# A change to a kernel

A Trainium2 kernel in Tile. Each change is traced through the code before it is run; then its result is given, and at the end why.

## The inputs

From the reference program:

~~~python
D_MODEL = 1024
BATCH = 1
SEQ = 2048
DEPTH = 1
CTX_LEN = 256
GRID_W = 64
ATT_HEADS = 8
ATT_KV_HEADS = 2
ATT_GROUP = ATT_HEADS // ATT_KV_HEADS
ATT_HEAD_DIM = 64
ATT_WIDTH = ATT_HEADS * ATT_HEAD_DIM
ATT_KV_WIDTH = ATT_KV_HEADS * ATT_HEAD_DIM
AXIS_DIM = ATT_HEAD_DIM // 2
ROPE_THETA = 10000.0
Q_BLOCK = 128
HG_HEADS = 4
HG_HEAD_DIM = 128
HG_WIDTH = HG_HEADS * HG_HEAD_DIM
MIX_WIDTH = ATT_WIDTH + HG_WIDTH
CHUNK = 64
D_FF = ((8 * D_MODEL // 3 + 255) // 256) * 256
EPS = 1e-6
IN_SIZES = (ATT_WIDTH, ATT_KV_WIDTH, ATT_KV_WIDTH, HG_WIDTH, HG_WIDTH, HG_WIDTH, HG_WIDTH, HG_WIDTH)
IN_COLS = sum(IN_SIZES)
IN_SPLIT_IDX = tuple(int(v) for v in np.cumsum(IN_SIZES)[:-1])
kernel_name = "hymba_gqa_hgrn2_prefix_dit_block"
_drawn_inputs = setup_inputs
def setup_inputs(seed: int = 0) -> dict:
    key = jax.random.key(seed)
    ks = jax.random.split(key, 17)
    nrm = lambda k, shape, s: jax.random.normal(k, shape, jnp.float32) * s
    return {
        "x": nrm(ks[0], (BATCH, SEQ, D_MODEL), 1.0),
        "c": nrm(ks[1], (BATCH, D_MODEL), 1.0),
        "ctx": nrm(ks[2], (BATCH, CTX_LEN, D_MODEL), 1.0),
        "c_ctx": nrm(ks[3], (D_MODEL,), 1.0),
        "w_mod": nrm(ks[4], (DEPTH, D_MODEL, 6 * D_MODEL), 0.5 * D_MODEL ** -0.5),
        "b_mod": nrm(ks[5], (DEPTH, 6 * D_MODEL), 0.02),
        "g_norm1": 1.0 + nrm(ks[6], (DEPTH, D_MODEL), 0.02),
        "w_in": nrm(ks[7], (DEPTH, D_MODEL, IN_COLS), D_MODEL ** -0.5),
        "g_q": 1.0 + nrm(ks[8], (DEPTH, ATT_HEAD_DIM), 0.02),
        "g_k": 1.0 + nrm(ks[9], (DEPTH, ATT_HEAD_DIM), 0.02),
        "lb_raw": nrm(ks[10], (DEPTH + 1, 2, HG_WIDTH), 0.5),
        "g_hg": 1.0 + nrm(ks[11], (DEPTH, HG_HEAD_DIM), 0.02),
        "w_out": nrm(ks[12], (DEPTH, MIX_WIDTH, D_MODEL), MIX_WIDTH ** -0.5),
        "g_norm2": 1.0 + nrm(ks[13], (DEPTH, D_MODEL), 0.02),
        "w_gu": nrm(ks[14], (DEPTH, D_MODEL, 2 * D_FF), D_MODEL ** -0.5),
        "w_down": nrm(ks[15], (DEPTH, D_FF, D_MODEL), D_FF ** -0.5),
        "g_final": 1.0 + nrm(ks[16], (D_MODEL,), 0.02),
    }
def setup_inputs(seed=0):
    import zlib
    import numpy as np
    out = dict(_drawn_inputs(seed))
    spreads = {}
    factors = {'ctx': 8.0,
     'c_ctx': 7.014,
     'g_norm1': 8.0,
     'g_q': 8.0,
     'g_k': 8.0,
     'lb_raw': 8.0,
     'g_hg': 8.0,
     'g_norm2': 8.0,
     'g_final': 2.861}
    for name, (base, spread) in spreads.items():
        noise = np.random.default_rng([zlib.crc32(name.encode()), seed]).standard_normal(out[name].shape)
        drawn = base * np.exp(spread * noise) if base else spread * noise
        out[name] = __import__('jax').numpy.asarray(drawn.astype(out[name].dtype))
    for name, factor in factors.items():
        out[name] = (out[name] * factor).astype(out[name].dtype)
    return out
~~~

## The kernel

This version passes the check below. Parts that the changes do not touch are left out, as marked.

~~~python
from contextlib import ExitStack
import numpy as np
import concourse.bass as bass
import concourse.tile as tile
from concourse import mybir
from concourse._compat import with_exitstack
F32 = mybir.dt.float32
F32R = mybir.dt.float32r
I32 = mybir.dt.int32
AF = mybir.ActivationFunctionType
ALU = mybir.AluOpType
AX = mybir.AxisListType
P = 128
D = 1024
KT = D // P
T = 2048
NC_TOK = 256
NTOK = T + NC_TOK
# ... lines 19 to 22 left out
NCH = T // P
QSCALE = 128 ** -0.5
ASCALE = 64 ** -0.5
QE = 2
# ... lines 27 to 53 left out
def block_kernel(ctx: ExitStack, tc: tile.TileContext, a: dict, out: bass.AP, dbg=None):
    nc = tc.nc
    PSUM = bass.MemoryType.PSUM
    f32v = lambda t: t.bitcast(F32)
    def pool(stack, name, bufs=1, space=None, side=None):
        kw = dict(name=name, bufs=bufs, reuse_waits="tile", side=side)
        if space is not None:
            kw["space"] = space
        return stack.enter_context(tc.tile_pool(**kw))
    def dram(name, shape):
        return tc.dram_tile(list(shape), F32, name=name)
    modrow = dram("s_mod", [2, 6 * D])
    s_hq = [dram(f"s_hq{h}", [P, T]) for h in range(NH)]
    s_f = [dram(f"s_f{h}", [P, NTOK * 2]) for h in range(NH)]
    s_i = [dram(f"s_i{j}", [NTOK, 256]) for j in range(2)]
    s_g = [dram(f"s_g{j}", [T, 256]) for j in range(2)]
    s_qraw = dram("s_qraw", [2, T, 256])
    s_kraw = dram("s_kraw", [NTOK, P])
# ... lines 72 to 78 stand in the diff
    NHF = NFF // 2
    s_hid = [{n: dram(f"s_hid{j}{n}", [NHF, P, 512]) for n in LEFT} for j in range(2)]
    s_wt = {n: dram(f"s_w{n}", [NHF, P, 512]) for n in RIGHT}
    cst = pool(ctx, "cst")
    identr = cst.tile([P, P], F32R, name="identr")
    ident = f32v(identr)
    with ExitStack() as st:
        ident0 = pool(st, "id0").tile([P, P], F32, name="ident0")
        nc.sync.dma_start(ident0, a["k_ident"])
        nc.vector.tensor_copy(identr, ident0)
    mhalf = cst.tile([P, 8], F32, name="mhalf")
    nc.gpsimd.memset(mhalf, -0.5)
    modc = cst.tile([P, 6, KT], F32, name="modc")
    gcol = cst.tile([P, 2, KT], F32, name="gcol")
    lbc = cst.tile([P, 2, 8], F32, name="lbc")
    def rstd_from(sp, ss, n, width, name, eng=None):
        ms = sp.tile([P, width], F32, tag="ms", name=f"ms_{name}")
        (eng or nc.vector).tensor_scalar(ms, ss, 1.0 / n, EPS, op0=ALU.mult, op1=ALU.add)
# ... lines 97 to 99 left out
    ones = cst.tile([P, 1], F32, name="ones")
    nc.gpsimd.memset(ones, 1.0)
# ... lines 102 to 104 left out
    def columns(sp, ps, name, srcs, dst, tag="rw"):
        n = sum(v.shape[0] for v in srcs)
        rw = sp.tile([P, 512], F32, tag=tag, name=f"rw_{name}", **({"bufs": QE} if tag == "qe" else {}))[:32, :P]
        o = 0
        for v in srcs:
            nc.sync.dma_start(rw[o:o + v.shape[0]], v)
            o += v.shape[0]
        pt = ps.tile([P, 512], F32, tag="t", name=f"pt_{name}")
        nc.tensor.transpose(pt[:, :n], rw[:n], ident[:n, :n])
        nc.vector.tensor_copy(dst, pt[:, :n])
    with ExitStack() as st:
        wmp = pool(st, "wmp", 8)
        sm = pool(st, "sm0", 2)
        ps_m = pool(st, "ps_m", 1, PSUM)
        ps_t = pool(st, "ps_t0", 2, PSUM)
        cc = sm.tile([P, KT, 2], F32, name="cc", bufs=1)
# ... lines 121 to 124 left out
        bcol = sm.tile([P, 2 * KT], F32, name="bcol", bufs=1)
        columns(sm, ps_t, "b", [a["b_mod"][0, :2 * D].rearrange("(k p) -> k p", p=P)], bcol)
        for j in range(8):
            wm = wmp.tile([P, KT, 256], F32, tag="wm", name=f"wm{j}")
            nc.sync.dma_start(wm, w_mod_r[:, :, j * 256:(j + 1) * 256])
            if j in DVE_MOD:
                for r in range(2):
                    acc = sm.tile([P, 256], F32, tag="acc", name=f"acc{j}{r}")
                    nc.vector.tensor_scalar(acc, wm[:, 0, :], sc[:, 0, r:r + 1], None, op0=ALU.mult)
                    for k in range(1, KT):
                        nc.vector.scalar_tensor_tensor(acc, wm[:, k, :], sc[:, k, r:r + 1], acc,
                                                       op0=ALU.mult, op1=ALU.add)
                    for i in range(2):
                        nc.tensor.matmul(pcol[:, 2 * j + i, r:r + 1], acc[:, i * P:(i + 1) * P], ones,
# ... lines 139 to 144 left out
            bm = sm.tile([2, 256], F32, tag="bm2", name=f"bm2{j}")
            nc.vector.tensor_copy(bm, pm[:2, :256])
            for i in range(2):
                nc.tensor.transpose(pcol[:, 2 * j + i, :], bm[:, i * P:(i + 1) * P], ident[:2, :2])
        columns(sm, ps_t, "g", [a["g_norm1"][0].rearrange("(k p) -> k p", p=P),
                                a["g_norm2"][0].rearrange("(k p) -> k p", p=P)],
                gcol.rearrange("p a k -> p (a k)"))
        for r in range(2):
            for which in range(2):
                ks = slice(which * KT, (which + 1) * KT)
                nc.vector.tensor_tensor(modc[:, 2 * r + 1 - which, :], pcol[:, ks, r], bcol[:, ks],
                                        op=ALU.add)
        for v in (0, 2):
            nc.vector.scalar_tensor_tensor(modc[:, v, :], modc[:, v, :], 1.0, gcol[:, 0, :],
                                           op0=ALU.add, op1=ALU.mult)
        lr = sm.tile([P, 2, 8], F32, name="lr", bufs=1)
        columns(sm, ps_t, "lb", [a["lb_raw"][l].rearrange("d (h p) -> (d h) p", p=P) for l in range(2)],
                lr.rearrange("p a k -> p (a k)"))
        lm = sm.tile([P, 8], F32, name="lm", bufs=1)
        nc.vector.tensor_tensor(lm, lr[:, 0, :], lr[:, 1, :], op=ALU.max)
        for l in range(2):
            nc.vector.tensor_tensor(lr[:, l, :], lr[:, l, :], lm, op=ALU.subtract)
        nc.scalar.activation(lr, lr, AF.Exp)
        nc.vector.tensor_tensor(lm, lr[:, 0, :], lr[:, 1, :], op=ALU.add)
        nc.vector.reciprocal(lm, lm)
        for l in range(2):
            nc.vector.tensor_tensor(lbc[:, l, :], lr[:, l, :], lm, op=ALU.mult)
    with ExitStack() as st:
        wst_p = pool(st, "wst", 1, side="right")
        w_pools = [pool(st, "wA", 1), pool(st, "wB", 1, side="right")]
        hTp = pool(st, "hT")
        ev = pool(st, "ev", NEV)
        sm = pool(st, "sm", 4)
# ... lines 178 to 182 left out
        xpp = pool(xp, "xp", 4, side="right")
        xp2 = pool(xp, "xp2", 1, side="right")
        ps_mm = pool(st, "ps_mm", 4, PSUM)
        nchunk = [0]
        def load_w(pieces):
# ... lines 188 to 198 left out
            nc.scalar.activation(wh, ws, AF.Copy)
            if i < 2:
                for q in range(4):
                    ks = slice(2 * q, 2 * q + 2)
                    (nc.vector if q % 2 else nc.gpsimd).tensor_tensor(
                        wl[:, ks, :], ws[:, ks, :], f32v(wh[:, ks, :]), op=ALU.subtract)
            else:
                nc.gpsimd.tensor_tensor(wl, ws, f32v(wh), op=ALU.subtract)
            return wh, wl
        first = []
        with ExitStack() as p1:
            ps_x = pool(p1, "ps_x", 4, PSUM)
            xh = pool(p1, "xh", 2)
            for gr in list(range(1, NTOK // 256)) + [0]:
                if gr == 0:
                    xp.close()
                    hTc = pool(st, "hTc", side="right")
                    hT[0] = [hTc.tile([P, KT, 256], F32R, name=f"hT{w}0") for w in "hl"]
                    xp2 = pool(p1, "xp3", 2, side="right")
                src = a["ctx"][0] if gr == 0 else a["x"][0, (gr - 1) * 256:gr * 256]
# ... lines 219 to 221 left out
                for j in range(2):
                    xt = (xpp if gr else xp2).tile([P, D], F32, tag="xt", name=f"xt{gr}_{j}")
                    nc.sync.dma_start(xt, src[j * P:(j + 1) * P, :])
# ... lines 225 to 228 left out
                    ss = sm.tile([P, 1], F32, tag="ss", name=f"ss{gr}_{j}")
                    nc.scalar.activation(jk, xt, AF.Square, accum_out=ss)
                    rs = rstd_from(sm, ss, D, 1, f"x{gr}_{j}")
                    nc.vector.tensor_scalar(xt, xt, rs, None, op0=ALU.mult)
# ... lines 233 to 238 left out
                for kk in range(KT // 2):
                    pt = ps_x.tile([P, 512], F32, tag="t", name=f"xT{gr}_{kk}")
                    for i in range(2):
                        for j, xt in enumerate(xs):
                            k = 2 * kk + i
                            nc.tensor.transpose(pt[:, i * 256 + j * P:i * 256 + (j + 1) * P],
                                                xt[:, k * P:(k + 1) * P], ident)
                    hh = xh.tile([P, 512], F32, tag="h", name=f"h{gr}_{kk}")
                    for i in range(2):
                        k = 2 * kk + i
                        cs = slice(i * 256, (i + 1) * 256)
                        if kk == 1:
                            nc.scalar.activation(hh[:, cs], pt[:, cs], AF.Identity,
# ... lines 252 to 326 left out
        def tiles_of(ctx_too):
            t = 0
            for b, n in enumerate(sizes):
# ... lines 330 to 333 left out
        def jobs_i(c, w):
            for b, j, t in tiles_of(True):
# ... lines 336 to 338 left out
                nc.scalar.activation(e[:, :256], pm[:, :256], AF.Copy)
                nc.sync.dma_start(s_i[c][t * P:(t + 1) * P, :], e[:, :256])
                yield
        def jobs_g(c, w):
            for b, j, t in tiles_of(False):
# ... lines 344 to 348 left out
                nc.vector.tensor_tensor(e3, e3, ghg[:, None, :].to_broadcast([P, 2, P]), op=ALU.mult)
                nc.sync.dma_start(s_g[c][(t - 2) * P:(t - 1) * P, :], e[:, :256])
                yield
        def jobs_q(c, w):
            for b, j, t in tiles_of(False):
# ... lines 354 to 356 left out
                nc.scalar.activation(e[:, :256], pm[:, :256], AF.Copy)
                nc.sync.dma_start(s_qraw[c, (t - 2) * P:(t - 1) * P, :], e[:, :256])
                yield
        def jobs_kv(_, w):
            tiles = list(tiles_of(True))
            for b, j, t in tiles[2:] + tiles[:2]:
# ... lines 363 to 365 left out
                nc.scalar.activation(e, pm[:, :256], AF.Copy)
# ... lines 367 to 369 left out
        def qk_side(t, c):
# ... lines 371 to 377 left out
            src = s_qraw[c, lt * P:(lt + 1) * P, :] if isq else s_kraw[t * P:(t + 1) * P, :]
            nc.sync.dma_start(raw, src)
            if lt is not None:
                cs = sm.tile([P, 2, 64], F32, tag="cs", name=f"cs{name}", bufs=2)
# ... lines 382 to 385 left out
            ss = sm.tile([P, 4], F32, tag="ss4", name=f"ss{name}")
            nc.vector.tensor_reduce(ss[:, :nh], hv(e[:, :n]), axis=AX.X, op=ALU.add)
            rs = rstd_from(sm, ss[:, :nh], 64, nh, f"q{name}")
            yield
            x = hv(e[:, :n])
            nc.vector.tensor_tensor(x, hv(raw), rs[:, :, None].to_broadcast([P, nh, 64]), op=ALU.mult)
            nc.vector.tensor_tensor(x, x, gqk[:, 0 if isq else 1, None, :].to_broadcast([P, nh, 64]),
                                    op=ALU.mult)
            if lt is not None:
# ... lines 395 to 398 left out
                for g in range(2):
                    for s in range(2):
                        nc.vector.tensor_tensor(
                            y5[:, :, g, s, :], x5[:, :, g, 1 - s, :],
                            sn[:, g, s, :][:, None, :].to_broadcast([P, nh, 16]), op=ALU.mult)
                yield
                nc.gpsimd.tensor_tensor(x, x, cs[:, 0, None, :].to_broadcast([P, nh, 64]), op=ALU.mult)
                nc.vector.tensor_tensor(x, x, y, op=ALU.add)
            yield
            if isq:
                sk = qp.tile([P, 512], F32R, tag="sk", name=f"s{name}", bufs=SK)
                nc.scalar.activation(sk[:, n:], e[:, :n], AF.Copy)
                nc.vector.tensor_tensor(sk[:, :n], e[:, :n], f32v(sk[:, n:]), op=ALU.subtract)
                for _ in range(LAG):
                    yield
                pt = ps_q.tile([P, 512], F32R, tag="pq", name=f"p{name}")
                for i in range(4):
                    half, pr = i // 2, i % 2
                    o = (1 - half) * n + pr * P
                    nc.tensor.transpose(pt[:, i * P:(i + 1) * P], sk[:, o:o + P], identr)
                nc.scalar.activation(sk, f32v(pt), AF.Copy)
                for hh in range(2):
                    nc.sync.dma_start(s_q[c][lt, :, :, hh, :].rearrange("a d x -> d a x"),
                                      f32v(sk[hh * 64:(hh + 1) * 64, :]).rearrange("d (a x) -> d a x", a=2))
                yield
            else:
                sf = qp.tile([P, 512], F32R, tag="sk", name=f"s{name}", bufs=SK)
                sk = sf[:, :256].rearrange("p (g s d) -> p g s d", g=2, s=2)
                nc.scalar.activation(sk[:, :, 0, :], x, AF.Copy)
                nc.vector.tensor_tensor(sk[:, :, 1, :], x, f32v(sk[:, :, 0, :]), op=ALU.subtract)
                for _ in range(LAG):
                    yield
                pt = ps_q.tile([P, 512], F32R, tag="pq", name=f"p{name}")
                for g in range(2):
                    nc.tensor.transpose(pt[:, g * P:(g + 1) * P], sk[:, g].rearrange("p a d -> p (a d)"),
                                        identr)
                nc.scalar.activation(sf[:, :256], f32v(pt[:, :256]), AF.Copy)
                for g in range(2):
                    nc.sync.dma_start(s_k[g][:, t * P:(t + 1) * P], f32v(sf[:, g * P:(g + 1) * P]))
                yield
        side = []
# ... lines 440 to 442 left out
        def pump(n):
            if mqueue and next(mqueue[0], 0) == 0:
                mqueue.pop(0)
            since[0] += 1
            if side and len(active) < n and since[0] >= SP:
                active.append(side.pop(0))
# ... lines 449 to 469 left out
        side += [qk_side(t, None) for t in range(NTOK // P)]
        order = ExitStack()
        order.enter_context(tc.manual_schedule(engines={mybir.EngineType.PE}))
        for i in range(2, len(steps)):
            f, c, _ = steps[i]
            wn = None
            if i in (3, 4):
                side += [qk_side(t + 2, c0) for t in range(NCH) for c0 in (i - 3,)]
# ... lines 478 to 480 left out
            if i == len(steps) - 2:
# ... lines 482 to 484 left out
                nc.vector.scalar_tensor_tensor(modc[:, 4, :], modc[:, 4, :], 1.0, gcol[:, 1, :],
                                               op0=ALU.add, op1=ALU.mult)
            for n, _ in enumerate(f(c, w)):
                if n == 1 and i + 1 < len(steps):
                    wn = load_w(steps[i + 1][2])
                if n >= 2:
                    pump(PUMP)
                    if f in (jobs_hq, jobs_f):
                        pump(PUMP)
            w = wn
        while side or active or mqueue:
            pump(PUMP)
        order.close()
    with ExitStack() as st:
# ... lines 499 to 505 stand in the diff
        hst = ExitStack()
        ps_mx = pool(hst, "ps_mx", 1, PSUM)
        ps_h = pool(hst, "ps_h", 2, PSUM)
        hc = pool(hst, "hc")
        up = pool(hst, "up", 1)
        hp = pool(hst, "hp", 1)
        kp = pool(hst, "kp", 6)
        smh = pool(hst, "smh", 4)
        mask = hc.tile([P, 7, P], I32, name="mask")
        for lv in range(7):
            mf = up.tile([P, P], F32, tag="kt", name=f"mf{lv}", bufs=3)
            nc.sync.dma_start(mf, a["k_mask"][:, lv, :])
            nc.vector.tensor_copy(mask[:, lv, :], mf)
        class Unit:
# ... lines 520 to 534 left out
            def prepare(self):
                h, u, n, F = self.h, self.u, self.n, self.F
                M = up.tile([P, 512], F32, tag="M", name=f"M{h}{u}_0", bufs=4)
                C = up.tile([P, 512], F32, tag="C", name=f"C{h}{u}_0", bufs=4)
# ... lines 539 to 543 left out
                self.M, self.C, self.T = M, C, F
                if u:
                    self.A = kp.tile([P, 512], F32, tag="A", name=f"A{h}{u}", bufs=6)
                    self.Q = kp.tile([P, 2, 512], F32, tag="Q", name=f"Q{h}{u}", bufs=6)
                    self.kk = up.tile([P, 512], F32, tag="o", name=f"kk{h}{u}", bufs=2)
                    nc.gpsimd.tensor_tensor(self.kk, M, C, op=ALU.add)
                    for d in range(2):
                        getattr(nc, QI).tensor_tensor(self.Q[:, 1 - d, :], self.q, F[:, :, d], op=ALU.mult)
            def diagonal(self):
                pa = ps_h.tile([P, 512], F32, tag="h", name=f"pd{self.h}{self.u}")
                for c in range(self.nch):
                    cs = slice(c * P, (c + 1) * P)
                    nc.tensor.matmul(pa[:, cs], self.kk[:, cs], self.q[:, cs], start=True, stop=True)
                nc.scalar.activation(self.A, pa, AF.Copy)
# ... lines 558 to 568 left out
            def level(self, pa=None):
                h, u, n, lv, M, C, Tt = self.h, self.u, self.n, self.lv, self.M, self.C, self.T
                hs = 1 << lv
                nb = n // hs
                if u:
                    nc.vector.copy_predicated(
                        self.A.rearrange("p (c i t) -> p c i t", i=2, t=64),
                        mask[:, lv].rearrange("p (i t) -> p i t", t=64)[:, None].to_broadcast([P, 4, 2, 64]),
                        pa.rearrange("p (c t) -> p c t", t=64)[:, :, None, :].to_broadcast([P, 4, 2, 64]))
# ... lines 578 to 581 left out
                if nb >= 4:
                    nc.gpsimd.tensor_tensor(strided(M2[:], 0, odim), strided(M[:], 0, odim),
                                            strided(Tt[:], 2, [[8, g4], [3, 2], [0, hs]]), op=ALU.mult)
                    idim = [[4 * hs, g4], [hs, 2], [1, hs]]
                    nc.gpsimd.tensor_tensor(strided(C2[:], hs, idim), strided(M[:], hs, idim),
                                            strided(Tt[:], 1, [[8, g4], [5, 2], [0, hs]]), op=ALU.mult)
                    cdim = [[4 * hs, g4], [1, 2 * hs]]
                    nc.scalar.activation(strided(M2[:], hs, cdim), strided(C[:], hs, cdim), AF.Copy)
                    nc.scalar.activation(strided(C2[:], 0, odim), strided(C[:], 0, odim), AF.Copy)
                if u:
# ... lines 592 to 594 left out
                    nc.gpsimd.tensor_tensor(Q4[:, 1, :, 1, :], Q4[:, 1, :, 1, :],
                                            T3[:, :, 0, 0][:, :, None].to_broadcast(sh), op=ALU.mult)
                    nc.gpsimd.tensor_tensor(Q4[:, 0, :, 0, :], Q4[:, 0, :, 0, :],
                                            T3[:, :, 1, 1][:, :, None].to_broadcast(sh), op=ALU.mult)
                T2 = up.tile([P, nb // 2, 2], F32, tag=f"T{lv}", name=f"T{h}{u}_{lv}",
                             bufs=8 if lv == 6 else 2)
                nc.vector.tensor_reduce(T2, Tt[:, :nb, :].rearrange("p (j s) d -> p j d s", s=2),
                                        axis=AX.X, op=ALU.mult)
                self.M, self.C, self.T = M2, C2, T2
                self.lv += 1
            def keys(self, d):
                h, u = self.h, self.u
                pk = ps_h.tile([P, 512], F32, tag="h", name=f"pk{h}{u}{d}")
                for c in range(self.nch):
                    src = (self.M, self.C)[(c + d) % 2]
                    nc.tensor.transpose(pk[:, c * P:(c + 1) * P], src[:, c * P:(c + 1) * P], ident)
                kt = kp.tile([P, 512], F32, tag="kb", name=f"kb{h}{u}", bufs=5) if d else \
                    up.tile([P, 512], F32, tag="kt", name=f"kt{h}{u}", bufs=3)
                nc.scalar.activation(kt[:, :self.n], pk[:, :self.n], AF.Copy)
                self.kt[d] = kt
            def forward(self, V, S):
                ps = ps_h.tile([P, 512], F32, tag="h", name=f"psf{self.h}{self.u}")
                for c in range(self.nch):
                    nc.tensor.matmul(ps[:, c * P:(c + 1) * P], self.kt[0][:, c * P:(c + 1) * P],
                                     V[:, self.t0 // P + c, :], start=True, stop=True)
                for c in range(self.nch):
                    g = self.t0 // P + c
                    if g == 0:
                        nc.vector.tensor_copy(S[:, 1, :], ps[:, :P])
                    else:
                        nc.vector.scalar_tensor_tensor(S[:, g + 1, :], S[:, g, :], self.T[:, c, 0:1],
                                                       ps[:, c * P:(c + 1) * P], op0=ALU.mult, op1=ALU.add)
            def backward(self, V):
                ps = ps_h.tile([P, 512], F32, tag="h", name=f"psb{self.h}{self.u}")
                for c in range(self.nch):
                    nc.tensor.matmul(ps[:, c * P:(c + 1) * P], self.kt[1][:, c * P:(c + 1) * P],
                                     V[:, self.t0 // P + c, :], start=True, stop=True)
                return ps.rearrange("p (c v) -> p c v", v=P)
        class Readout:
# ... lines 634 to 636 left out
            def context(self):
                ps = self.ctx.backward(self.V)
                c = smh.tile([P, P], F32, tag="Sc", name=f"Sc{self.h}", bufs=2)
                nc.scalar.activation(c, ps[:, 0, :], AF.Copy)
                self.state(15, ps[:, 1, :], self.ctx.T[:, 0, 1:2], c)
            def state(self, g, x, coef, add):
                t = self.states[g] = smh.tile([P, P], F32, tag="Sb", name=f"Sb{self.h}_{g}", bufs=8)
                nc.vector.scalar_tensor_tensor(t, x, coef, add, op0=ALU.mult, op1=ALU.add)
            def chain(self, u):
                ps = self.units[u].backward(self.V)
                for c in range(3, -1, -1):
                    g = (u - 1) * 4 + c
                    if g:
                        self.state(g - 1, self.states[g], self.units[u].T[:, c, 1:2], ps[:, c, :])
            def output(self, u):
                h, A, Q = self.h, self.units[u].A, self.units[u].Q
                po = self.po = ps_h.tile([P, 512], F32, tag="h", name=f"po{h}{u}")
                for c in range(3, -1, -1):
                    g = (u - 1) * 4 + c
                    cs = slice(c * P, (c + 1) * P)
                    nc.tensor.matmul(po[:, cs], A[:, cs], self.V[:, g + 2, :], start=True, stop=False)
                    nc.tensor.matmul(po[:, cs], Q[:, 1, cs], self.S[:, g + 2, :], start=False, stop=False)
                    nc.tensor.matmul(po[:, cs], Q[:, 0, cs], self.states.pop(g), start=False, stop=True)
                o = self.o = up.tile([P, 512], F32, tag="o", name=f"o{h}{u}", bufs=2)
                nc.scalar.activation(o, po, AF.Square)
                ss = smh.tile([P, 4], F32, tag="ss4", name=f"sso{h}{u}")
                nc.vector.tensor_reduce(ss, o.rearrange("p (c v) -> p c v", v=P), axis=AX.X, op=ALU.add)
                self.rs = rstd_from(smh, ss, P / QSCALE ** 2, 4, f"o{h}{u}", nc.gpsimd)
                nc.gpsimd.tensor_scalar(self.rs, self.rs, QSCALE, None, op0=ALU.mult)
# ... lines 666 to 668 left out
            def store(self, u):
                o3 = self.o.rearrange("p (c v) -> p c v", v=P)
                nc.vector.tensor_tensor(o3, self.po.rearrange("p (c v) -> p c v", v=P),
                                        self.rs[:, :, None].to_broadcast([P, 4, P]), op=ALU.mult)
                nc.gpsimd.tensor_tensor(o3, o3, self.gt, op=ALU.mult)
                nc.sync.dma_start(s_hg[self.h][(u - 1) * 512:u * 512].rearrange("(c p) v -> p c v", p=P), o3)
        class Recurrence:
            def __init__(self):
# ... lines 677 to 681 left out
                for n in range(4 * NH):
# ... lines 683 to 690 left out
                    elif n % 4 < 3:
# ... lines 692 to 747 left out
            def step(self, r, j):
# ... lines 749 to 751 left out
                if (r, j) in self.plan:
                    f, args = self.plan.pop((r, j))
# ... lines 754 to 764 left out
                pa = ps_h.tile([P, 512], F32, tag="h", name=f"pa{live[0][1].h}{live[0][1].u}{live[0][1].lv}")
                for i, u in live:
                    u.scores(pa[:, i * 256:(i + 1) * 256])
                yield
                for i, u in live:
                    u.level(pa[:, i * 256:(i + 1) * 256])
                    if u.lv == 7:
                        del self.lanes[i]
                yield
        NKT = NTOK // P
        BATCH = 6
        LAGT = 3
        class Item:
# ... lines 778 to 784 stand in the diff
                for dup in range(2):
                    nc.sync.dma_start(f32v(self.qa[dup * 64:(dup + 1) * 64, :]),
# ... lines 787 to 810 stand in the diff
                pm = ps_h.tile([P, 512], F32, tag="h", name=f"pn{self.nm}")
                nc.tensor.transpose(pm[:4, :P], self.neg, ident)
# ... lines 813 to 819 stand in the diff
                if k % 2 == 0:
                    self.pairs[p] = pp.tile([P, 1024], F32, tag="p", name=f"p{self.nm}_{p}")
                s = ps_st.tile([P, 512], F32, tag="s", name=f"s{nm}")
                ks = slice(k * P, (k + 1) * P)
                nc.tensor.matmul(s, KS[self.g][:, ks], self.qa, start=True, stop=False)
# ... lines 825 to 888 stand in the diff
        events = {}
        def at(tick, f, *args):
            events.setdefault(tick, []).append((f, args))
        for n, it in enumerate(items):
            if n:
                at(NKT * (n - 1) - 6, it.load)
                at(NKT * (n - 1) + 4, it.load_low)
                for c, x in enumerate(CHUNKS):
                    at(NKT * (n - 1) + x, it.chunk, c)
                at(NKT * (n - 1) + 14, it.maxima)
        rec = Recurrence()
        STEPS = {0: 0, 1: 1, 3: 2, 4: 3, 6: 4, 7: 5}
        border = ExitStack()
        border.enter_context(tc.manual_schedule(engines={mybir.EngineType.PE}))
# ... lines 903 to 909 stand in the diff
            items[0].chunk(c)
        items[0].maxima()
        for x in sorted(x for x in events if x < 0):
            for f, args in events.pop(x):
                f(*args)
        for x in range(NKT * NIT + 1):
            n, k = divmod(x, NKT)
            item = items[n] if n < NIT else None
            if x % 9 == 0:
                rec.begin(x // 9)
            if item is None:
                assert not rec.lanes and not rec.plan and rec.late is None
                items[-1].products(NKT - BATCH)
# ... lines 923 to 930 left out
                mp = pool(p5, "mp", 2)
                wsp = pool(p5, "wsp", 3)
                ps_y = pool(p5, "ps_y", 2, PSUM)
                ps_mt = pool(p5, "ps_mt", 2, PSUM)
                for k in range(KT):
                    ws = wsp.tile([P, D], F32, tag="ws", name=f"wos{k}")
                    nc.sync.dma_start(ws, a["w_out"][0, k * P:(k + 1) * P, :])
                    nc.scalar.activation(wo[k][0], ws, AF.Copy)
                    (nc.vector if k in WOV else nc.gpsimd).tensor_tensor(
                        wo[k][1], ws, f32v(wo[k][0]), op=ALU.subtract)
                nc.sync.dma_start(gate1, rows_bcast(modrow[0, 2 * D:3 * D]))
                mixed = {}
                def mix_token(t):
# ... lines 944 to 968 stand in the diff
                rec.step(x // 9, j)
                if j != 5:
                    next(rec.beside, 0)
            for f, args in events.pop(x, ()):
                f(*args)
            made = iter(())
            if x % 9 == 8:
                made = rec.round()
                next(made, 0)
            if x % BATCH == LAGT - 1 and x >= BATCH:
# ... lines 979 to 985 stand in the diff
        vA = pool(st, "vA", 8 * KT // 2, side="right")
        tmp = pool(st, "tmp", 10, side="right")
        ps0 = pool(st, "ps0", 4, PSUM, "right")
        t512 = lambda n: tmp.tile([P, 512], F32, tag="x", name=n)
        KH = KT // 2
        raw, V = {}, {}
        serial = [0]
        def slot(pl, dt=F32R):
            serial[0] += 1
            return pl.tile([P, 512], dt, tag="x", name=f"x{serial[0]}")
        def parts(name, src, eng, ph, pl):
            hi, lo = slot(ph), slot(pl)
            nc.scalar.activation(hi, src, AF.Copy)
            eng.tensor_tensor(lo, src, f32v(hi), op=ALU.subtract)
# ... lines 1000 to 1002 left out
        def project_token(t):
            rw = slice(t * P, (t + 1) * P)
            mh, ml = mixed.pop(t)
            xn = [t512(f"xn{t}{hf}") for hf in range(2)]
            x1 = mp.tile([P, D], F32, tag="x1", name=f"x1_{t}")
            ss = sm.tile([P, 2], F32, tag="ss2", name=f"ss2_{t}")
            for hf in range(2):
                cs = slice(hf * 512, (hf + 1) * 512)
                nc.sync.dma_start(xn[hf], a["x"][0, rw, cs])
            for hf in range(2):
                cs = slice(hf * 512, (hf + 1) * 512)
                py = ps_y.tile([P, 512], F32, tag="y", name=f"y{t}_{hf}")
                for k in range(KT):
                    for i, (m, w) in enumerate(((mh, wo[k][0]), (mh, wo[k][1]), (ml, wo[k][0]))):
                        nc.tensor.matmul(py, m[:, k, :], w[:, cs],
                                         start=(k == 0 and i == 0), stop=(k == KT - 1 and i == 2))
                nc.vector.tensor_tensor(x1[:, cs], py, gate1[:, cs], op=ALU.mult)
                nc.vector.tensor_tensor(x1[:, cs], x1[:, cs], xn[hf], op=ALU.add)
                nc.scalar.activation(xn[hf], x1[:, cs], AF.Square, accum_out=ss[:, hf:hf + 1])
                if hf == 0 and (t + 1) % NCH != NCH // 2:
                    mix_token((t + 1) % NCH)
            nc.sync.dma_start(s_x1[rw, :], x1)
            s1 = sm.tile([P, 1], F32, tag="ss", name=f"ss1_{t}")
            nc.vector.tensor_tensor(s1, ss[:, 0:1], ss[:, 1:2], op=ALU.add)
            rs = rstd_from(sm, s1, D, 1, f"x2_{t}")
            for hf in range(2):
                nc.vector.tensor_scalar(xn[hf], x1[:, hf * 512:(hf + 1) * 512], rs, None, op0=ALU.mult)
            return xn
        def normed_block(blk, xns):
            tb = blk % 2
            for k in range(KT):
                pt = ps0.tile([P, 512], F32, tag="b", name=f"nt{blk}_{k}")
                for j in range(4):
                    o = k % 4 * P
                    nc.tensor.transpose(pt[:, j * P:(j + 1) * P], xns[j][k // 4][:, o:o + P], ident)
                r, kr = divmod(k, KT // 2)
                x = slot(vA if blk >= 2 else ep if blk == 0 else vB, F32)
                if blk == 1 and k % 2:
                    nc.scalar.activation(x, pt, AF.Identity, scale=modc[:, 4, k:k + 1], bias=modc[:, 5, k:k + 1])
                else:
                    nc.vector.tensor_scalar(x, pt, modc[:, 4, k:k + 1], modc[:, 5, k:k + 1],
                                            op0=ALU.mult, op1=ALU.add)
# ... lines 1045 to 1052 left out
        def early_sums():
            for (r, tb), (r0, tb0), (r1, tb1) in (((0, 0), (0, 1), (0, 0)), ((0, 1), (1, 1), (0, 1))):
                for k in range(KH):
                    nc.vector.tensor_tensor(raw[r, tb, k], raw[r0, tb0, k], raw[r1, tb1, k], op=ALU.subtract)
                yield
        before = iter(())
# ... lines 1059 to 1072 left out
        wraw = pool(st, "wraw", 2, side="right")
        vB = pool(st, "vB", 6 * KH, side="right")
        ps1 = pool(st, "ps1", 4, PSUM, "right")
        bank = lambda n, p: p.tile([P, 512], F32, tag="b", name=n)
        def build(pair):
            def diff(x, y):
                t = t512(f"d{serial[0]}_{len(V)}")
                nc.vector.tensor_tensor(t, x, y, op=ALU.subtract)
                return t
            if pair == 0:
# ... lines 1083 to 1088 left out
                for r, n in enumerate(("B11", "B21")):
# ... lines 1090 to 1094 left out
            T1 = [raw.pop((0, 0, k)) for k in range(KH)]
# ... lines 1096 to 1099 left out
            for k, t in enumerate(T1):
                nc.vector.tensor_tensor(t, raw[1, 1, k], t, op=ALU.subtract)
# ... lines 1102 to 1104 left out
            for k in range(KH):
                parts("B22", raw.pop((1, 1, k)), nc.gpsimd if pair else nc.vector, vB, vB)
            yield
            T4 = [diff(raw.pop((1, 0, k)), T2.pop(0)) for k in range(KH)]
            for k in range(KH):
                parts("T3", raw.pop((0, 1, k)), nc.vector, vA, vA)
# ... lines 1111 to 1114 left out
        def hidden(pair, side, made):
            with ExitStack() as d1:
# ... lines 1117 to 1119 left out
                def weights(ff):
                    nm = f"{pair}_{ff}"
                    g, u = (wraw.tile([P, KT, P], F32, tag=f"w{ab}", name=f"w{nm}{ab}") for ab in range(2))
                    for ab, w in enumerate((g, u)):
# ... lines 1124 to 1128 left out
                    def parts(n, src, eng):
                        hi, lo = ((wva if n in ("A11", "A12") else wvb).tile([P, H, P], F32R, tag="v", name=f"{n}{x}{nm}")
                                  for x in "hl")
                        nc.scalar.activation(hi, src, AF.Copy)
                        eng.tensor_tensor(lo, src, f32v(hi), op=ALU.subtract)
                        out[n] = hi, lo
                    def total(n, x, y, op):
                        t = wsum.tile([P, H, P], F32, tag="s", name=f"{n}{nm}")
# ... lines 1137 to 1141 left out
                    s1 = total("S1", a21, a22, ALU.add)
                    parts("S1", s1, nc.gpsimd)
                    s2 = total("S2", s1, a11, ALU.subtract)
                    parts("S2", s2, nc.vector)
                    s4 = total("S4", a12, s2, ALU.subtract)
                    parts("S4", s4, nc.vector)
                    s3 = total("S3", a11, a21, ALU.subtract)
# ... lines 1149 to 1151 left out
                def product(acc, w, x, start, stop):
                    for k in range(KH):
                        for i, (wi, xi) in enumerate(((0, 0), (0, 1), (1, 0))):
                            nc.tensor.matmul(acc, w[wi][:, k, :], x[xi][k],
                                             start=(start and k == 0 and i == 0),
                                             stop=(stop and k == KH - 1 and i == 2),
                                             skip_group_check=True)
# ... lines 1159 to 1172 left out
                for n, ff in enumerate(order):
                    half, j = divmod(ff, NHF)
                    nm = f"{pair}_{ff}"
                    ws, W, A, r0 = nxt
                    B, C = (bank(f"p{b}{nm}", ps1) for b in "BC")
# ... lines 1178 to 1240 left out
        def down(pair, side):
            with ExitStack() as d2:
# ... lines 1243 to 1264 left out
                def exact(i):
# ... lines 1266 to 1269 left out
                    for f in range(2):
                        src = t[:, f * 512:(f + 1) * 512]
# ... lines 1272 to 1358 left out
        for _ in todo:
# ... lines 1360 to 1396 left out
~~~

## The check

Each version is built for the chip and then run in the instruction-level simulator with its race detector on. The run must end, and the outputs must be finite and agree with the reference within bounds. A version can fail by a data race, a semaphore race, a deadlock, NaN or inf, wrong values, a read of memory that it has not written, or a refusal by the build. The simulator fills memory that was never written with NaN and refuses most reads of bytes that still belong to an earlier tile. Tile gives a tile its slot at its first write; tiles of one tag take their slots in the order in which the code first writes them, while other ready work may be reordered; a deadlock over slots is found when the kernel is built. The race detector takes semaphore waits and drains, with what follows from them, as order. Queue order serves between TensorE's matmuls and transposes, except in the row-tile case below; on another engine it does not order a compute instruction's write after an earlier compute instruction's read, whatever the distance. It also counts as data races, when nothing orders them, two engines on one PSUM bank and 32-partition quadrant, reads included; two matmuls from different row tiles of one tiling mode into one bank and quadrant; and two Pool instructions in which different Q7 cores both read or both write the same 16 partitions, the cores being counted from each operand's start partition. A wait on an engine's compute instruction covers its earlier compute instructions. Most reads of SBUF or PSUM bytes last written under another tensor's name are refused, padding included.

## Change 1, to the kernel above

~~~diff
--- before.py
+++ after.py
@@ -72,7 +72,7 @@
     s_q = [dram(f"s_q{j}", [NCH, 2, 64, 2, 256]) for j in range(2)]
     s_k = [dram(f"s_k{j}", [P, NTOK]) for j in range(2)]
     s_v = dram("s_v", [NTOK, P])
-    s_att = [dram(f"s_att{j}", [T, 256]) for j in range(2)]
+    s_att = [dram(f"s_att{j}", [256, T]) for j in range(2)]
     s_hg = [dram(f"s_hg{h}", [T, P]) for h in range(NH)]
     s_x1 = dram("s_x1", [T, D])
     s_h2 = [dram(f"s_h2{j}", [P, KT, 512]) for j in range(2)]
@@ -499,7 +499,7 @@
         kvp = pool(st, "kvp", 1, side="right")
         qpl = pool(st, "qpl", 1, side="right")
         sm = pool(st, "sma", 3, side="right")
-        pp = pool(st, "pp", 5, side="right")
+        pp = pool(st, "pp", 6, side="right")
         op = pool(st, "op", 1, side="right")
         ps_st = pool(st, "ps_st", 3, PSUM, side="right")
         ps_av = pool(st, "ps_av", 1, PSUM, side="right")
@@ -778,7 +778,7 @@
             def __init__(self, n, qt, g):
                 self.n, self.qt, self.g = n, qt, g
                 self.nm = f"{qt}_{g}"
-                self.pairs, self.av = {}, None
+                self.pairs, self.sums, self.av = {}, {}, None
             def load(self):
                 self.qa = qpl.tile([P, 512], F32R, tag="qa", name=f"qa{self.nm}", bufs=3)
                 src = s_q[self.g][self.qt]
@@ -787,24 +787,26 @@
                                       src[0].rearrange("d h x -> d (h x)"))
             def load_low(self):
                 self.qb = QB[self.n % 2]
-                nc.sync.dma_start(f32v(self.qb[:64, :]), s_q[self.g][self.qt, 1].rearrange("d h x -> d (h x)"))
+                nc.sync.dma_start(f32v(self.qb[64:, :]), s_q[self.g][self.qt, 1].rearrange("d h x -> d (h x)"))
             def chunk(self, c):
                 if c == 0:
-                    self.mn = sm.tile([P, 4, 3], F32, tag="mn", name=f"mn{self.nm}")
-                s = ps_mx.tile([P, 1024], F32, tag="x", name=f"mx{self.nm}_{c}")
-                K = KS[self.g]
+                    self.mn = sm.tile([P, 4, 5], F32, tag="mn", name=f"mn{self.nm}")
+                s = ps_mx.tile([P, 2, 512], F32, tag="x", name=f"mx{self.nm}_{c}")
+                sides = ((0, KS[self.g]), (1, KB))
+                def part(o, h0, k0, n):
+                    for i, K in sides:
+                        ps = slice(i * 64, (i + 1) * 64)
+                        nc.tensor.matmul(s[:, i, o:o + n], self.qa[ps, (h0 + i) * P:(h0 + i + 1) * P],
+                                         K[ps, k0:k0 + n], start=True, stop=True)
                 if c < 8:
-                    h, k0 = c // 2, c % 2 * 1024
-                    for o in range(0, 1024, 512):
-                        nc.tensor.matmul(s[:, o:o + 512], self.qa[:, h * P:(h + 1) * P], K[:, k0 + o:k0 + o + 512],
-                                         start=True, stop=True)
-                    nc.vector.tensor_reduce(self.mn[:, h, c % 2:c % 2 + 1], s, axis=AX.X, op=ALU.min)
+                    h, k = c // 4 * 2, c % 4
+                    part(0, h, k * 512, 512)
+                    nc.vector.tensor_reduce(self.mn[:, h:h + 2, k], s, axis=AX.X, op=ALU.min)
                 else:
-                    for h in range(4):
-                        nc.tensor.matmul(s[:, h * 256:(h + 1) * 256], self.qa[:, h * P:(h + 1) * P], K[:, 2048:],
-                                         start=True, stop=True)
-                    nc.vector.tensor_reduce(self.mn[:, :, 2], s.rearrange("p (h k) -> p h k", h=4),
-                                            axis=AX.X, op=ALU.min)
+                    for h in range(0, 4, 2):
+                        part(h * 128, h, 2048, 256)
+                    nc.vector.tensor_reduce(self.mn[:, :, 4].rearrange("p (h i) -> p i h", i=2),
+                                            s.rearrange("p i (h k) -> p i h k", h=2), axis=AX.X, op=ALU.min)
                     self.neg = sm.tile([P, 4], F32, tag="neg", name=f"neg{self.nm}")
                     nc.vector.tensor_reduce(self.neg, self.mn, axis=AX.X, op=ALU.min)
             def maxima(self):
@@ -813,7 +815,7 @@
                 mr = sm.tile([4, P], F32R, tag="mr", name=f"mr{self.nm}", bufs=2)
                 nc.scalar.activation(mr, pm[:4, :P], AF.Copy)
                 for h in range(4):
-                    nc.sync.dma_start(f32v(self.qb[64:65, h * P:(h + 1) * P]), f32v(mr[h:h + 1, :]))
+                    nc.sync.dma_start(f32v(self.qb[0:1, h * P:(h + 1) * P]), f32v(mr[h:h + 1, :]))
             def scores(self, k):
                 nm = f"{self.nm}_{k}"
                 p = k // 2
@@ -825,64 +827,57 @@
                 nc.tensor.matmul(s, KB[:, ks], self.qb, start=False, stop=True)
                 o = k % 2 * 512
                 nc.scalar.activation(self.pairs[p][:, o:o + 512], s, AF.Exp, scale=-1.0)
-                if k % 2:
+                if k % BATCH == 3:
                     self.add(p)
             def add(self, p):
-                t = self.pairs
-                if p == 3:
-                    self.da = op.tile([P, 1024], F32, tag="da", name=f"da{self.nm}")
-                    nc.vector.tensor_tensor(self.da, t[0], t[3], op=ALU.add)
-                elif p == 6:
-                    nc.vector.tensor_tensor(self.da, self.da, t[6], op=ALU.add)
-                elif p == 2:
-                    self.ga = op.tile([P, 1024], F32, tag="ga", name=f"ga{self.nm}")
-                    nc.gpsimd.tensor_tensor(self.ga, t[1], t[2], op=ALU.add)
-                elif p in (4, 5, 7, 8):
-                    nc.gpsimd.tensor_tensor(self.ga, self.ga, t[p], op=ALU.add)
-                if p == 8:
-                    nc.gpsimd.tensor_tensor(self.ga, self.ga, self.da, op=ALU.add)
-                    self.sum = op.tile([P, 512], F32, tag="sum", name=f"sum{self.nm}")
-                    nc.vector.tensor_tensor(self.sum, self.ga[:, :512], self.ga[:, 512:], op=ALU.add)
+                t = self.sums[p // 3] = op.tile([P, 1024], F32, tag="ps", name=f"ps{self.nm}_{p}")
+                nc.gpsimd.tensor_tensor(t, self.pairs[p - 1], self.pairs[p], op=ALU.add)
             def products(self, k0):
                 if k0 == 0:
                     self.av = ps_av.tile([P, 512], F32, tag="av", name=f"av{self.nm}")
-                for c in range(2):
-                    for k in range(k0, k0 + BATCH):
-                        i = k % 2
-                        o = k % 2 * 512 + c * 256
-                        nc.tensor.matmul(self.av[i * 64:(i + 1) * 64, c * 256:(c + 1) * 256],
+                for k in range(k0, k0 + BATCH):
+                    for i in range(2):
+                        o = k % 2 * 512 + i * 256
+                        nc.tensor.matmul(self.av[i * 64:(i + 1) * 64, :256],
                                          VS[:, k, self.g * 64:(self.g + 1) * 64],
                                          self.pairs[k // 2][:, o:o + 256],
-                                         start=(c == 0 and k < 2), stop=(c == 1 and k >= NKT - 2),
-                                         skip_group_check=True)
+                                         start=(k == 0), stop=(k == NKT - 1), skip_group_check=True)
+                b = k0 // BATCH
+                for n, t in enumerate((self.sums.pop(b), self.pairs[3 * b + 2])):
+                    for o in range(0, 1024, 512):
+                        for i in range(4):
+                            nc.tensor.matmul(self.av[i * 32:(i + 1) * 32, 256:384], one32,
+                                             t[:, o + i * P:o + (i + 1) * P], start=False,
+                                             stop=(b == 2 and n == 1 and o > 0), skip_group_check=True)
                 if k0 + BATCH == NKT:
-                    self.ot = op.tile([P, 512], F32, tag="ot", name=f"ot{self.nm}")
-                    nc.scalar.activation(self.ot, self.av, AF.Copy)
+                    self.li = op.tile([P, P], F32, tag="li", name=f"li{self.nm}")
+                    nc.vector.reciprocal(self.li, self.av[:, 256:384])
+                    self.ot = op.tile([P, 256], F32, tag="ot", name=f"ot{self.nm}")
+                    nc.scalar.activation(self.ot, self.av[:, :256], AF.Copy)
             def finish(self, ps, tag):
-                pl = ps.tile([P, 512], F32, tag=tag, name=f"pl{self.nm}")
-                for c in range(4):
-                    nc.tensor.matmul(pl[:, c:c + 1], self.sum[:, c * P:(c + 1) * P], ones, start=True, stop=True)
-                po = ps.tile([P, 512], F32, tag=tag, name=f"pof{self.nm}")
-                for c in range(4):
-                    nc.tensor.transpose(po[:, c * P:(c + 1) * P], self.ot[:, c * P:(c + 1) * P], ident)
-                li = sm.tile([P, 4], F32, tag="li", name=f"li{self.nm}")
-                nc.vector.reciprocal(li, pl[:, :4])
-                oo = op.tile([P, 4, P], F32, tag="oo", name=f"oo{self.nm}")
-                nc.vector.tensor_tensor(oo, po.rearrange("p (c x) -> p c x", x=P),
-                                        li[:, :, None].to_broadcast([P, 4, P]), op=ALU.mult)
-                fo = op.tile([P, 256], F32, tag="fo", name=f"fo{self.nm}")
-                o5 = oo.rearrange("p (hh pr) (s d) -> p hh pr s d", hh=2, s=2)
-                nc.gpsimd.tensor_tensor(fo.rearrange("p (pr hh d) -> p hh pr d", pr=2, hh=2),
-                                        o5[:, :, :, 0, :], o5[:, :, :, 1, :], op=ALU.add)
-                nc.sync.dma_start(s_att[self.g][self.qt * P:(self.qt + 1) * P, :], fo)
+                pb = ps.tile([P, 512], F32, tag=tag, name=f"pb{self.nm}")
+                for e in range(2):
+                    nc.tensor.matmul(pb[:, e * P:(e + 1) * P], pick[:, e, :], self.li, start=True, stop=True)
+                oo = op.tile([P, 256], F32, tag="oo", name=f"oo{self.nm}")
+                nc.vector.tensor_tensor(oo, self.ot, pb[:, :256], op=ALU.mult)
+                for i in range(2):
+                    nc.sync.dma_start(s_att[self.g][i * P:(i + 1) * P, self.qt * P:(self.qt + 1) * P]
+                                      .rearrange("(e d) t -> d e t", e=2),
+                                      oo[i * 64:(i + 1) * 64, :].rearrange("d (e t) -> d e t", e=2))
         KS = [kvp.tile([P, NTOK], F32R, name=f"K{g}") for g in range(2)]
         KB = kvp.tile([P, NTOK], F32R, name="KB")
         VS = kvp.tile([P, NKT, P], F32, name="VS")
         QB = [qpl.tile([P, 512], F32R, name=f"qb{i}") for i in range(2)]
-        nc.gpsimd.memset(f32v(KB[64:, :]), 0.0)
-        nc.gpsimd.memset(f32v(KB[64:65, :]), -1.0)
+        one32 = kvp.tile([P, 32], F32, name="one32")
+        nc.gpsimd.memset(one32, 1.0)
+        pick = kvp.tile([P, 2, P], F32, name="pick")
+        nc.gpsimd.memset(pick, 0.0)
+        for i in range(4):
+            nc.gpsimd.memset(pick[i * 32:i * 32 + 1, i % 2, i // 2 * 64:(i // 2 + 1) * 64], 1.0)
+        nc.gpsimd.memset(f32v(KB[:64, :]), 0.0)
+        nc.gpsimd.memset(f32v(KB[0:1, :]), -1.0)
         for t in QB:
-            nc.gpsimd.memset(f32v(t[64:, :]), 0.0)
+            nc.gpsimd.memset(f32v(t[:64, :]), 0.0)
         items = [Item(g * NCH + qt, qt, g) for g in range(2) for qt in range(NCH)]
         NIT = len(items)
         CHUNKS = (-3, -1, 0, 2, 3, 5, 7, 9, 11)
@@ -903,7 +898,7 @@
         items[0].load()
         nc.sync.dma_start(f32v(KS[0]), s_k[0])
         items[0].load_low()
-        nc.sync.dma_start(f32v(KB[:64, :]), s_k[0][:64, :])
+        nc.sync.dma_start(f32v(KB[64:, :]), s_k[0][:64, :])
         nc.sync.dma_start(VS, s_v.rearrange("(t p) v -> p t v", p=P))
         nc.sync.dma_start(f32v(KS[1]), s_k[1])
         for c in range(9):
@@ -944,25 +939,25 @@
                     rw = slice(t * P, (t + 1) * P)
                     mx = mp.tile([P, D], F32, tag="mix", name=f"mix{t}")
                     for g in range(2):
-                        nc.sync.dma_start(mx[:, g * 256:(g + 1) * 256], s_att[g][rw, :])
+                        nc.sync.dma_start(mx[:, g * 256:(g + 1) * 256].rearrange("p (c t) -> p c t", t=P),
+                                          s_att[g][:, rw].rearrange("(c p) t -> p c t", p=P))
                     for h in range(NH):
                         nc.sync.dma_start(mx[:, 512 + h * P:512 + (h + 1) * P], s_hg[h][rw, :])
                     mh = mp.tile([P, KT, P], F32R, tag="mh", name=f"mh{t}")
                     ml = mp.tile([P, KT, P], F32R, tag="ml", name=f"ml{t}")
-                    for kk in range(2):
-                        pt = ps_mt.tile([P, 512], F32, tag="t", name=f"mt{t}_{kk}")
-                        for i in range(4):
-                            k = kk * 4 + i
-                            nc.tensor.transpose(pt[:, i * P:(i + 1) * P], mx[:, k * P:(k + 1) * P], ident)
-                        pv = pt.rearrange("p (k t) -> p k t", t=P)
+                    pt = ps_mt.tile([P, 512], F32, tag="t", name=f"mt{t}")
+                    for i in range(4):
+                        nc.tensor.transpose(pt[:, i * P:(i + 1) * P], mx[:, 512 + i * P:512 + (i + 1) * P], ident)
+                    for kk, (src, eng) in enumerate(((mx[:, :512], nc.gpsimd), (pt, nc.vector))):
+                        pv = src.rearrange("p (k t) -> p k t", t=P)
                         nc.scalar.activation(mh[:, kk * 4:kk * 4 + 4, :], pv, AF.Copy)
-                        nc.vector.tensor_tensor(ml[:, kk * 4:kk * 4 + 4, :], pv,
-                                                f32v(mh[:, kk * 4:kk * 4 + 4, :]), op=ALU.subtract)
+                        eng.tensor_tensor(ml[:, kk * 4:kk * 4 + 4, :], pv,
+                                          f32v(mh[:, kk * 4:kk * 4 + 4, :]), op=ALU.subtract)
                     mixed[t] = mh, ml
                 mix_token(NCH // 2)
                 break
             if k == 0 and n == NCH:
-                nc.sync.dma_start(f32v(KB[:64, :]), s_k[1][:64, :])
+                nc.sync.dma_start(f32v(KB[64:, :]), s_k[1][:64, :])
             item.scores(k)
             j = STEPS.get(x % 9)
             if j is not None:
@@ -979,7 +974,7 @@
                 y = x - LAGT + 1 - BATCH
                 items[y // NKT].products(y % NKT)
             next(made, 0)
-            if k == 11 and n:
+            if k == 5 and n:
                 items[n - 1].finish(ps_h, "h")
     with ExitStack() as st:
         sm = pool(st, "smf", 4, side="right")
~~~

### Trace

1. Hunks in order.
- `s_att` becomes `[256, T]`, features by tokens.
- `pp` goes from 5 to 6 slots of 4096 bytes.
- `Item` gains `sums`.
- `load_low` writes `qb[64:]` instead of `qb[:64]`.
- `chunk` now uses two 64-row tiles, `s` as `[P, 2, 512]` and `mn` as `[P, 4, 5]`.
- `maxima` writes row 0 of `qb`.
- `add` makes one Pool sum per six key tiles, in tag `ps` of `op`.
- `products` puts the two row halves of `av` on different queries and adds column sums at columns 256:384.
- `finish` multiplies by picked reciprocals and stores the result transposed.
- `one32` and `pick` are new, and the `KB` halves swap.
- `mix_token` loads attention already transposed.
- `finish` moves from `k == 11` to `k == 5`.

2. Space. `op` loses da 4096, ga 4096, sum 2048, oo 2048, fo 1024 and ot 2048 bytes. It gains ps 4096, li 512, ot 1024 and oo 1024. `pp` grows by 4096, `pick` takes 1024 and `one32` 128. The total shrinks, so space is no concern.

3. Score operands. `KB[64:]` is K high and `KB[0:1]` is -1 over zeros. `qb[64:]` is q low and `qb` row 0 is the minimum. `KB[:, ks]` against `qb` therefore gives K high times q low minus the minimum, as before. Rows 1 to 63 are zeroed on both sides by the memsets.

4. `chunk`, first trip: c=0 gives h=0, k=0. Row tile 0 (`qa[0:64]`, head 0) writes `s[:, 0]`; row tile 1 (`qa[64:128]`, head 1) writes `s[:, 1]`. Each 512 fp32 run is one 2 KiB bank, so do two row tiles share a bank? They do not: i selects the bank. For c=7, h=2, k=3, keys 1536 to 2047 are covered. For c=8, offsets 0 and 256 hold heads 0/1 and 2/3, and `"p (h i) -> p i h"` maps head 2h+i to the matching entry. All five columns of `mn` are written before `neg`. Dropping K low only shifts the maximum slightly, and softmax cancels that.

5. Does `KB` hold the right group in `chunk`? Item 16 (g=1) has chunks at ticks 18·15-3 to 18·15+11, yet `KB[64:]` is reloaded at tick 288 under `if k == 0 and n == NCH`. Its column blocks 1 and 3 therefore take their minimum from group 0 keys. Item 17 has chunks 0 and 1 at 285 and 287, stale as well. The shift cancels in the softmax unless it is off by about 88, where exp would overflow or every term would vanish. With g_q and g_k scaled by 8, the logits have a deviation near 64 and the row maxima sit near 210; two such maxima differ by tens. An overflow in 256 rows is possible but not likely.

6. `add` and `products`. Sums are made at k=3, 9 and 15 from pairs 0+1, 3+4 and 6+7; `products` adds pairs 2, 5 and 8. `products(0)` runs at x=8, `products(6)` at 14 and `products(12)` at 20. The single `ps` slot is rewritten at 9, 15 and 21, each after its reader in issue order. Five pairs are live at x=8, within 6 slots.

7. PSUM bits in `av`. At k=0, i=0 starts quadrants 0 and 1, and i=1 starts quadrants 2 and 3. The Trainium skill's PSUM page says `first_mm` clears the whole bank on the written quadrants, so the later `start=False` writes at columns 256:384 overwrite first and then add. Each 32-row block is its own quadrant, and every element read later is written. All these matmuls contract over 128 rows, so no row tiles differ.

8. Pool writes to `pick`. The full memset writes partitions 32, 64 and 96 with cores 2, 4 and 6, while the one-row memsets start there and count as core 0. Is the pair ordered? It is an overlapping write-after-write on one tile; Tile tracks WAW and generates the semaphores, which orders it.

9. Denominators. Sum block i is column block i of the pair. `pick[i*32, i % 2, i // 2 * 64...]` gives row half i//2 and column half i%2 the value `li[i*32]`. `av` row half i holds columns i·256 to i·256+255, so its column half e is block 2i+e. The two agree.

10. What is block 2i+e? In `qk_side`, `pt` row hh·64+d of column part pr holds feature pr·128+hh·64+d. The DMA puts it at `s_q[..., hh, pr*128+x]`. Block index is therefore 2·hh+pr. The removed `finish` confirms it: `"p hh pr s d"` on reading, and `fo` laid out `"p (pr hh d)"`, feature pr·128+hh·64+d.

11. The new store: i is hh and e is pr. `s_att[self.g][i * P:(i + 1) * P, ...]` with `"(e d) t -> d e t"` puts it at row hh·128+pr·64+d. For hh=0, pr=1 that is row 64, where the old code had 128. For hh=1, pr=0 it is row 128, where the old code had 64. The ends 0 and 192 match. Rows 64 to 127 and 128 to 191 are thus exchanged in each group.

12. Does a later line undo the exchange? `mix_token` reads `"(c p) t -> p c t"`, so `mx` block g·2+c holds row c·128+p, copied straight to `mh[:, 0:4]`. `wo[k]` is loaded from `a["w_out"][0, k * P:(k + 1) * P, :]` unchanged, and `project_token` pairs `m[:, k, :]` with `wo[k]`. No line restores the order. Four of eight attention heads meet the wrong rows of `w_out`.

13. Rest. `finish` at k=5 follows `products(12)` at k=2, which writes `li` and `ot`. It takes one `ps_h` tile instead of two, at the same phase of nine as `maxima` at k=14. The recurrence's holdings are partly left out, but the demand only falls. Pool reads `mx` from SBUF, and VectorE takes the PSUM half, so both are legal.

14. Ranking. The head exchange of steps 11 and 12 is certain on every schedule, finite and large in the residual. The stale `KB` of step 5 could bring a NaN first, with a smaller chance. The forecast is wrong values.

Verdict before the run: it gives wrong values (chance of passing: 4 in 100).

### Result

The version produced NaN or inf.

~~~text
NonfiniteError: li1_1_14380 has 32 nonfinite elements, 0.1953125%
~~~

## Trying a fix

Step 5 found it. `li1_1` is item 17; 32 of 16384 elements is one query across one quadrant. Stale chunks 0 and 1 overshoot its maximum, so the sum likely vanishes and its reciprocal is inf. Steps 11 and 12 found the second fault, mended with it: exchanged heads.

~~~diff
--- before.py
+++ after.py
@@ -793,8 +793,9 @@
                     self.mn = sm.tile([P, 4, 5], F32, tag="mn", name=f"mn{self.nm}")
                 s = ps_mx.tile([P, 2, 512], F32, tag="x", name=f"mx{self.nm}_{c}")
-                sides = ((0, KS[self.g]), (1, KB))
+                early = self.n in (NCH, NCH + 1)
+                sides = ((0, 0, KS[self.g]), (1, 0, KS[self.g]) if early else (1, 64, KB))
                 def part(o, h0, k0, n):
-                    for i, K in sides:
-                        ps = slice(i * 64, (i + 1) * 64)
+                    for i, r0, K in sides:
+                        ps = slice(r0, r0 + 64)
                         nc.tensor.matmul(s[:, i, o:o + n], self.qa[ps, (h0 + i) * P:(h0 + i + 1) * P],
                                          K[ps, k0:k0 + n], start=True, stop=True)
@@ -862,6 +863,6 @@
                 nc.vector.tensor_tensor(oo, self.ot, pb[:, :256], op=ALU.mult)
                 for i in range(2):
-                    nc.sync.dma_start(s_att[self.g][i * P:(i + 1) * P, self.qt * P:(self.qt + 1) * P]
-                                      .rearrange("(e d) t -> d e t", e=2),
+                    nc.sync.dma_start(s_att[self.g][:, self.qt * P:(self.qt + 1) * P]
+                                      .rearrange("(e h d) t -> h d e t", e=2, h=2)[i],
                                       oo[i * 64:(i + 1) * 64, :].rearrange("d (e t) -> d e t", e=2))
         KS = [kvp.tile([P, NTOK], F32R, name=f"K{g}") for g in range(2)]
~~~

Items 16 and 17 take both heads from `KS[1][0:64]` against `qa[0:64]`, which holds the same queries; item 18 starts at tick 303, after the reload. Bank 1 changes row tile only between chunks, with a reduction in between. The store puts block 2i+e at row e·128+i·64+d, which matches `w_out`. No space is added. The remaining risks are the rearranged DRAM access, the Pool memsets of `pick`, and left-out lines. Chance of passing: 85 in 100.

The patched version passed the check.

The pass bears out the two hunks together; only the first touches what `li` is computed from. The zero sum stays likely, and no run tested the store hunk alone. It was not run on a chip. The patch cures the stale read: every chunk now reads its own group's keys. It gives up the two row tiles for items 16 and 17, though item 17's chunks 2 to 8 follow the reload and could keep them. A second `KB` would spare both, at 9216 bytes per partition, if that space were first made free.

## Why change 1 failed

A softmax shift cancels only while some term survives exp and none overflows. That is arithmetic, and every access here is ordered, so a chip would be harmed too (not run). Before the change `K = KS[self.g]` served all heads, from copies loaded at the start; `KB` was read only by `scores`, after its reload. The second fault's rule comes from the code: the store must keep the feature order that `w_out` expects.

The trace in hindsight. Step 5 found the lines but closed them with a guess: "possible but not likely". It allowed the shift to miss by "tens", with logits of deviation near 64, and did not carry the tail through. With maxima near 210, the spread of a maximum is roughly 64/3.3, near 19. The difference of two then exceeds 100 in some tenths of a percent of rows.

The step also counted "256 rows", which is item 16 alone (heads 1 and 3). Head 1 of item 17 adds 128, giving 384 stale row-heads. About one failure was therefore to be expected, and step 14 ranked it too low. Step 5's closing sentence weighed only overflow, although the step had also named the case in which "every term would vanish"; the message points more to that one, underflow to a zero sum.

The head exchange of steps 10 to 12 is real on the code. The first run stopped before it could show, and the patched version, which passed, stores block 2i+e at row e·128+i·64+d.

To carry over. When a softmax shift is taken from keys other than those scored, multiply the tail probability of a gap beyond about 88 to 100 by the number of affected rows before calling it harmless. In a pipelined loop, check which reload precedes each early chunk of the next group.
